# A change to a kernel

A Trainium2 kernel in raw Bass. Each change is traced through the code before it is run; then its result is given, and at the end why.

## The inputs

From the reference program:

~~~python
D_MODEL = 1024
BATCH = 1
SEQ = 256
DEPTH = 2
GRID_W = 64
CTX_LEN = 256
Q_BLOCK = 128
ROPE_BASE = 10000.0
EPS = 1e-6
MLA_HEADS = 8
MLA_NOPE = 64
MLA_ROPE = 32
MLA_QK = MLA_NOPE + MLA_ROPE
MLA_V = 64
MLA_Q_RANK = 384
MLA_KV_RANK = 256
GQA_HEADS = 8
GQA_KV_HEADS = 2
GQA_GROUP = GQA_HEADS // GQA_KV_HEADS
GQA_DIM = 64
FOUR_GROUPS = 4
FOUR_GROUP_DIM = 128
FOUR_WIDTH = FOUR_GROUPS * FOUR_GROUP_DIM
D_FF = 2816
CONV_W = 3
N_BRANCH = 3
KV_COLS = MLA_KV_RANK + MLA_ROPE + 2 * GQA_KV_HEADS * GQA_DIM
Q_COLS = MLA_Q_RANK + GQA_HEADS * GQA_DIM
FOUR_START = KV_COLS + Q_COLS
GATE_START = FOUR_START + FOUR_WIDTH
IN_COLS = GATE_START + N_BRANCH * D_MODEL
N_MIXERS = 3
D_HEAD = 64
ROT_DIM = D_HEAD // 4
ROPE_THETA = 500000.0
PLE_DIM = 256
RMS_EPS = 1e-6
NEG_INF = -1e30
N_NORMS = 8
A_PAIRS = ((128, 1), (512, 4), (2048, 16))
A_HEADS = 8
A_BLOCK = 64
B_HEADS = 16
B_KV_HEADS = 4
B_RADIUS = 128
B_BLOCK = 128
C_HEADS = 16
NA_ROWS = 8
NA_COLS = 16
NA_QC = 16
def setup_inputs(seed=0):
    out = dict(first_inputs(seed))
    for name, value in second_inputs(seed + 1).items():
        if name != "x":
            out[name + "_2"] = value
    return out
def setup_inputs(seed=0):
    import zlib
    import numpy as np
    out = dict(_drawn_inputs(seed))
    spreads = {}
    factors = {'g_norm1': 8.0,
     'g_norm2': 5.304,
     'g_cq': 8.0,
     'g_ckv': 8.0,
     'g_qn_mla': 8.0,
     'g_kn_mla': 8.0,
     'g_qn_gqa': 8.0,
     'g_kn_gqa': 8.0,
     'conv_b': 6.952,
     'b_sink_2': 8.0,
     'norm_g_2': 8.0}
    for name, (base, spread) in spreads.items():
        noise = np.random.default_rng([zlib.crc32(name.encode()), seed]).standard_normal(out[name].shape)
        drawn = base * np.exp(spread * noise) if base else spread * noise
        out[name] = __import__('jax').numpy.asarray(drawn.astype(out[name].dtype))
    for name, factor in factors.items():
        out[name] = (out[name] * factor).astype(out[name].dtype)
    return out
~~~

## The kernel

This version passes the check below. Parts that the changes do not touch are left out, as marked.

~~~python
from contextlib import ExitStack
import numpy as np
import concourse.bass as bass
from concourse import mybir
F32 = mybir.dt.float32
F32R = mybir.dt.float32r
ALU = mybir.AluOpType
ACT = mybir.ActivationFunctionType
AX_X = mybir.AxisListType.X
P = 128
T = 256
NT = T // P
D = 1024
KD = D // P
DEPTH = 2
EPS = 1e-6
GRID_W = 64
T_COS = T // 2 + 1
MLA_H, NOPE, ROPE, MLA_V = 8, 64, 32, 64
QK = NOPE + ROPE
Q_RANK, KV_RANK = 384, 256
GQA_H, GQA_KV, DH = 8, 2, 64
FG, FD = 4, 128
# ... lines 24 to 30 left out
C_F = C_QG + GQA_H * DH
C_GATE = C_F + FG * FD
# ... lines 33 to 35 left out
A_G, A_H = 3, 8
# ... lines 37 to 40 left out
NEG = -1e30
RAW, SPLIT = 4, 4
# ... lines 43 to 50 stand in the diff
    out, at = {}, 0
    for name, n in parts:
# ... lines 53 to 75 left out
MOD_SLOTS, MOD_W = 4, 32
PIECE, IN_PIECES = 96, (3, 7, 11)
COUNTS = ("n", "u", "x", "tk", "rq", "rr", "a", "v", "pn", "sa", "sd", "sq", "nt", "ng")
class Stage:
    def __init__(self, kind, counts, before, l=None, s=None, which=None, splits=None, full=None, kc=None, units=None,
                 w=None, conv=None, name=None, heads=None, chunks=None, part=None, j=None, half=None, dup=None, wide=None, blocks=None, pad=None, mod=None):
        self.kind, self.counts = kind, counts
        self.l, self.s, self.which, self.splits, self.full, self.kc, self.units = l, s, which, splits, full, kc, units
        self.w, self.conv, self.name, self.heads, self.chunks, self.part = w, conv, name, heads, chunks, part
        self.j, self.half, self.dup, self.wide, self.blocks, self.pad, self.mod = j, half, dup, wide, blocks, pad, mod
        (self.n, self.u, self.x, self.tk, self.rq, self.rr, self.a, self.v, self.pn, self.sa, self.sd,
         self.sq, self.nt, self.ng) = (before[k] for k in COUNTS)
def plan():
    out = []
    def add(kind, n=0, u=0, x=0, tk=0, rq=0, rr=0, a=0, v=0, pn=0, sa=0, sd=0, sq=0, nt=0, ng=0, **args):
        out.append((kind, dict(n=n, u=u, x=x, tk=tk, rq=rq, rr=rr, a=a, v=v, pn=pn, sa=sa, sd=sd, sq=sq, nt=nt, ng=ng), args))
    def gemm(kind, units, kc, **args):
        add(kind, n=units * len(slot_shapes(kc)), u=units, kc=kc, units=units, **args)
    def attend(name, heads, blocks, s, mod=None):
# ... lines 95 to 183 left out
    stages, before = [], dict.fromkeys(COUNTS, 0)
    for kind, counts, args in out:
        stages.append(Stage(kind, counts, before, **args))
        before = {k: before[k] + counts[k] for k in COUNTS}
# ... lines 188 to 194 stand in the diff
    return [st.tk + per * s + j for j in range(per)]
def turn_order(dup):
    if dup:
        return [(0, 0), (0, 1), (1, 0), (1, 1), (1, 2), (1, 3), (0, 2), (0, 3)] + [(1, c) for c in range(4, B_H // 2)]
    return [(q, g * A_H // 2 + c) for c in range(A_H // 2) for q in (1, 0) for g in range(A_G)]
# ... lines 200 to 206 stand in the diff
        shapes[-1:] = [1, 1]
# ... lines 208 to 210 left out
    if st.kind not in ("gates", "up") or st.units < 2 * PAIRS:
# ... lines 212 to 217 left out
def rounds(st, j, i, h, ring, lead=0):
    per = len(slot_shapes(st.kc))
    return i * (PAIRS * per // ring) + ((st.n + lead + j * per + h) // ring + 1)
def over_units(eng, st, body, chain=None, steps=0):
# ... lines 222 to 241 left out
def wait_count(eng, sem, value):
    if not isinstance(value, int) or value > 0:
        eng.wait_ge(sem, value)
# ... lines 245 to 252 left out
        self.eng, self.sem, self.n, self.extra = eng, sem, 0, 0
# ... lines 254 to 258 left out
STAGES, TOTAL = plan()
def build(nc, dram, out):
    with ExitStack() as ctx:
        def sem(name):
            return ctx.enter_context(nc.semaphore(name))
        def sb(name, shape):
            return ctx.enter_context(nc.sbuf_tensor(name, shape, F32))
        raw = sb("raw", [P, RAW, SK, SN])
# ... lines 267 to 275 left out
        ssq = sb("ssq", [P, 2, 4])
        rs = sb("rs", [P, 2, 16])
# ... lines 278 to 286 stand in the diff
            made = []
            for name, offset, shape, dt in tensors:
                with ExitStack() as lay:
                    if offset:
                        lay.enter_context(nc.sbuf_tensor(f"before_{name}", [P, offset], F32))
# ... lines 292 to 304 stand in the diff
        hhi, rhi, probT1 = region(KD * T + LINES - SHIFT, [("hhi", 0, [P, KD, T], F32R), ("rhi", LINES - SHIFT, [P, KD, T], F32R),
                                                   ("probT1", 0, [P, KD, T], F32)])
        probT = [probT0, probT1]
        pp = sb("pp", [P, 3072])
# ... lines 309 to 321 stand in the diff
             ("b1_qgT", o1["qgT"], [P, GQA_H // 2, T], F32),
             ("b1_gT", o1["gT"], [P, 24, T], F32),
             ("b1_kT", o1["kT"], [P, MLA_H, 2 * T], F32),
             ("b1_kgT", o1["kgT"], [P, GQA_KV, 2 * T], F32),
# ... lines 326 to 332 stand in the diff
             ("b2_qkvB", 4096, [P, NT, W_B], F32),
             ("b2_kdup", 8192, [P, NT, B_KV, 2, DH], F32),
# ... lines 335 to 352 left out
        diag = {2: pp[:, 2 * KD * P:3 * KD * P], 5: xn[:, 0, :]}
        kdup1 = sil.reshape([P, 2 * T])[:, :].rearrange("p (t k e d) -> p t k e d", t=NT, e=2, d=DH)
# ... lines 355 to 361 stand in the diff
        dft_t = const("cs", NT * T).rearrange("p (t n) -> p t n", t=NT)
        rope_tab = {"m": (const("cm", NT * 16), const("sm", NT * 16), 16),
# ... lines 364 to 369 left out
        G0 = [ctx.enter_context(nc.psum_tensor(f"G{b}", [P, SN], F32)) for b in range(2)]
        S = ctx.enter_context(nc.psum_tensor("S", [P, 4 * SN], F32))
        TB = [ctx.enter_context(nc.psum_tensor(f"TB{b}", [P, SN], F32)) for b in range(2)]
# ... lines 373 to 377 left out
        lo_done = [sem(f"lo{r}_done") for r in range(SPLIT)]
        bank_done = [sem("bank0_done"), sem("bank1_done")]
        bank_free = [sem("bank0_free"), sem("bank1_free")]
        extra_done = [sem("extra0_done"), sem("extra1_done")]
        tr_done = [sem("tr0_done"), sem("tr1_done")]
        tr_free = [sem("tr0_free"), sem("tr1_free")]
# ... lines 384 to 401 left out
        rows_ready = sem("rows_ready")
# ... lines 403 to 408 stand in the diff
        four_hi = sem("four_hi")
# ... lines 410 to 416 left out
        flo_done = sem("flo_done")
# ... lines 418 to 439 left out
        pair_done = sem("pair_done")
# ... lines 441 to 456 left out
        def rows_base(st):
            full = st.full if st.kind in ("prep", "ctrans", "heads") else st.s == LAT or st.l < DEPTH - 1
            return 0 if full else C_ASIDE
        def inside(st):
            return inner(STAGES[STAGES.index(st) - 1]) is st
        def modulation(st, c):
# ... lines 463 to 468 stand in the diff
            c0 = (first + count - 1 - i) * SN
            return dram["w_mod"][l].rearrange("(c p) n -> p c n", p=P)[:, :, c0:c0 + SN]
        def mods_needed(st):
# ... lines 472 to 477 stand in the diff
            last = max(st.mod[3])
# ... lines 479 to 511 left out
        def split_weights(st, j, i, k, on_slot, which=None):
# ... lines 513 to 520 left out
        def over_chunks(eng, st, split, before, between, after, chain=None, steps=0):
# ... lines 522 to 576 left out
        def turned(st):
            outs = []
            if st.kind == "ctrans":
                outs = [(unsplit[:, c, :], col(f"gc{st.l}", c), None) for c in range(5 if st.full else 2)]
            elif st.kind == "gqat":
                keys = slice(st.s * T, (st.s + 1) * T)
                outs = [(kgT[:, g, keys], None, None) for g in range(GQA_KV)]
                if st.full:
                    outs += [(qgT[:, c, :], None, None) for c in range(GQA_H // 2)]
            elif st.kind == "mlat":
# ... lines 587 to 593 stand in the diff
        def prob_banks(st, s):
            to = probT[s // 2 % 2]
            nb, t = st.blocks, s % 2
# ... lines 597 to 600 left out
        def before(st, kind):
            return [z for z in STAGES[:STAGES.index(st)] if z.kind == kind][-1]
# ... lines 603 to 606 left out
        def split_kv(copy, st, k, b):
            src = acc(st, k, b).rearrange("p (h d) -> p h d", h=4)
            keys = kcat[:, b, k * 4 * QK:(k + 1) * 4 * QK].rearrange("p (h d) -> p h d", h=4)
# ... lines 610 to 613 left out
        def _(sp):
            def source(st, k, h):
# ... lines 616 to 622 left out
                elif st.kind == "ukv":
                    w, c0, n = dram["w_ukv"][st.l], k * SN, SN
# ... lines 625 to 631 stand in the diff
                        w = w[idx]
                    c0, n = column_unit(st, k) * SN, SN
# ... lines 634 to 638 left out
            sp.dma_start(cols[:, :], dram["cols"]).then_inc(ld_cols, 16)
            def load_mod(st, i):
                g = mod_base[st] + i
                wait_count(sp, mod_used, g - 1)
                src = mod_source(st, i)
# ... lines 644 to 653 left out
            def load_unit(st, k, j, i):
                per = len(slot_shapes(st.kc))
                for h in range(per):
                    n0 = st.n + j * per + h
                    r = n0 % RAW
                    wait_count(sp, lo_done[(n0 - RAW) % SPLIT], rounds(st, j, i, h, SPLIT, -RAW))
                    src, kc, n = source(st, k, h)
                    dst = raw[:, r, 0:kc, 0:n]
                    if st.kind == "up":
                        two = [(dst[:, :, a * n // 2:(a + 1) * n // 2], src[:, :, a]) for a in range(2)]
                    elif kc == 2:
                        two = [(dst[:, c], src[:, c]) for c in range(2)]
                    else:
                        two = [(dst[:, 0, z], src[:, 0, z]) for z in (slice(0, n // 2), slice(n // 2, n))]
                    for d_, s_ in two:
                        sp.dma_start(d_, s_).then_inc(slot_full[r], 16)
            sp.wait_ge(raw_set, 1)
            for st in STAGES:
                def load_gain():
                    if st is gains[0]:
                        sp.wait_ge(gtb_free, 1)
                    else:
                        before = gains[gains.index(st) - 1]
                        wait_units(sp, bank_free, before.u + before.units)
                    sp.dma_start(gtB[:, :], dram["norm_g_2"][st.l][st.j:st.j + 1].partition_broadcast(P))\
# ... lines 679 to 689 stand in the diff
                    load_gain()
                def load(k, j, i):
# ... lines 692 to 704 left out
        def _(pe):
# ... lines 706 to 856 left out
            def transposes(q, blocks, parts=P):
                b = q % 2
                if q >= 2:
                    pe.wait_ge(tr_free[b], q // 2)
                for n, blk in enumerate(blocks):
                    tr = pe.transpose(TB[b][0:parts, n * P:(n + 1) * P], blk, ident)
                tr.then_inc(tr_done[b], 1)
            def turn_heads(st, n0, n1):
                src, w = (qkvB, 0) if st.dup else (qkvA, A_G * A_H * DH)
                for n in range(n0, n1):
                    blks = []
                    for q, c in turn_order(st.dup)[2 * n:2 * n + 2]:
                        for t in range(NT):
                            if not q and st.dup:
                                blks.append(kdupB[:, t, c].rearrange("p e d -> p (e d)"))
                            else:
                                blks.append(src[:, t, (0 if q else w) + c * P:(0 if q else w) + (c + 1) * P])
# ... lines 874 to 895 stand in the diff
                                           kT2[lo, g * A_H // 2 + c, rows_q if g else slice(0, T)]) for g in range(A_G)])
                    if s >= 2:
                        pe.wait_ge(exp_done, 2 * (st.a + s - 1))
                    at_ = [(2 * (s % 2) + j) * SN for j in range(2)]
                    for both in zip(*parts):
                        for j, (q, k) in enumerate(both):
                            w = k.shape[-1]
                            mm = pe.matmul(S[:, at_[j]:at_[j] + w], q, k, start=True, stop=True, skip_group_check=True)
# ... lines 904 to 910 stand in the diff
                        transposes(q, blocks[z * SN // P:(z + 1) * SN // P])
                def values(s):
                    name, c, _ = pairs_[s // 2]
                    t, p = s % 2, s // 2
                    G, turned_ = value_bank(st, p), probT[p % 2]
                    for q in turn_banks(st, s):
                        pe.wait_ge(tr_free[q % 2], q // 2 + 1)
                    pe.wait_ge(rden_ready, st.a + s + 1)
# ... lines 919 to 928 stand in the diff
                            if name == "mla":
                                v = v1[:, z, h, :]
# ... lines 931 to 938 left out
                            mm = pe.matmul(G[j * DH:(j + 1) * DH, rows_q], v, turned_[:, j * nb + z, rows_q],
                                           start=z == 0, stop=z == nb - 1, skip_group_check=True)
                    if t == 1:
                        mm.then_inc(pair_done, 1)
                branches = STAGES[STAGES.index(st) + 1]
                wait_units(pe, bank_free, st.u)
                for s in range(n + VALUE_LAG):
                    if heads2 and s in (2, 4):
                        ready = heads2.counts["tk"] if s == 4 else 2 if heads2.dup else 2 * A_G
                        wait_transposed(pe, tr_free, heads2.tk + ready)
                    if s < n:
# ... lines 950 to 955 stand in the diff
                        mod_unit(st, st.mod[3].index(s))
# ... lines 957 to 963 left out
            for st in STAGES:
# ... lines 965 to 1003 left out
                elif st.kind == "four1":
                    for b in range(2):
                        c0 = C_F + (2 * st.part + b) * FD
                        wait_count(pe, bank_free[b], st.u + 1 - PAIRS)
                        for t in range(NT):
                            mm = pe.matmul(acc(st, 0, b)[:, 0:T], qkv1[:, t, c0:c0 + FD], dft_t[:, t, :], start=t == 0, stop=t == NT - 1)
                        mm.then_inc(extra_done[b], 1)
                elif st.kind == "four2":
                    for g in range(FG):
                        b = g % 2
                        wait_count(pe, bank_free[b], st.u + g // 2 + 1 - PAIRS)
                        pe.matmul(acc(st, g // 2, b)[:, 0:T_COS], const("cd", FD), spectrum[g][:, 0:T_COS], start=True, stop=True,
# ... lines 1016 to 1027 stand in the diff
                    turn_heads(st, 0, TURNED[st.dup][0])
                    wait_transposed(pe, tr_free, st.tk + TURNED[st.dup][0])
# ... lines 1030 to 1052 left out
        def _(act):
# ... lines 1054 to 1085 left out
            def evac(q, parts):
                act.wait_ge(tr_done[0], q // 2 + 1)
                for src, dst, scale, bias in parts:
                    if scale is None:
                        ins = act.copy(dst, src)
                    elif bias is None:
                        ins = act.activation(dst, src, ACT.Copy, scale=scale)
                    else:
                        ins = act.activation(dst, src, ACT.Identity, scale=scale, bias=bias)
                ins.then_inc(tr_free[0], 1)
# ... lines 1096 to 1111 left out
            act.wait_ge(mod_used, mods[0].mod[2])
            for n in range(LEAD - 1):
                hi_part(act, n, n, n // RAW + 1, n // SPLIT + 1)
            for st in STAGES:
# ... lines 1116 to 1122 stand in the diff
                            act.activation(warm[:, :], ident[:, 0:1], ACT.Exp)
                        if split:
                            act.wait_ge(tr_free[0], q // 2 + 1)
# ... lines 1126 to 1134 left out
                if st.kind == "norm2":
                    for c in range(KD):
# ... lines 1137 to 1144 left out
                        if by_residue(st):
                            src, dst = by_token(src), by_class(dst)
# ... lines 1147 to 1153 left out
                elif st.kind == "in":
                    def rows_in(k, j, i):
# ... lines 1156 to 1158 left out
                        act.copy(qkv1[:, 0, base + c0:base + c1], acc(st, j, 0)[:, 0:c1 - c0]).then_inc(bank_free[0], 1)
                        if k == 0 and early(st):
                            act.wait_ge(bank_free[1], st.u + 1)
                            for t in range(NT):
# ... lines 1163 to 1168 stand in the diff
                            for z, (c0, n) in enumerate(((0, KV_RANK), (C_CQ, Q_RANK))):
                                if t or z:
# ... lines 1171 to 1202 left out
                elif st.kind == "four2":
                    for g in range(FG):
                        act.wait_ge(extra_done[g % 2], st.x + g // 2 + 1)
                        act.copy(fourAB[:, g, T:], acc(st, g // 2, g % 2)[:, 0:T]).then_inc(bank_free[g % 2], 1)
                    for g in range(FG):
                        act.wait_ge(four_sums, 3 * (FG * fours.index(st) + g + 1))
                        act.copy(oThi1[:, 8 + g, :], spectrum[g]).then_inc(four_hi, 1)
                elif st.kind == "attn":
                    if st.name == "own":
                        act.activation(warm[:, :], ident[:, 0:1], ACT.Exp)
                    pairs_ = head_pairs(st)
# ... lines 1214 to 1219 stand in the diff
                        act.wait_ge(pair_done, pair0 + p + 1)
                        act.copy(osum[:, 2 + p % 2, :], value_bank(st, p)[:, T:2 * T]).then_inc(rden_spread, 1)
# ... lines 1222 to 1227 stand in the diff
                            spread((s - VALUE_LAG - 2) // 2)
# ... lines 1229 to 1232 left out
                        if s < n:
                            act.wait_ge(max_done, g + 1)
                            if s >= 3:
                                for q in turn_banks(st, s - 3):
                                    act.wait_ge(tr_done[q % 2], q // 2 + 1)
# ... lines 1238 to 1249 stand in the diff
                                    p = (s - TURN_LAG) // 2
                                    if p >= 2:
                                        act.wait_ge(pair_done, pair0 + p - 1)
                                    evac(q, parts)
                        if st.mod:
                            if VALUE_LAG + 2 < s < n + VALUE_LAG + 2 and s % 2 == 1:
                                sums_hi((s - VALUE_LAG - 3) // 2)
                            for h in [h for h, step_ in enumerate(lead_steps(st, n)) if step_ == s]:
                                act.wait_ge(mod_used, mod_base[st] + st.mod[2])
# ... lines 1259 to 1364 left out
        def _(dve):
# ... lines 1366 to 1387 left out
            def evac(q, parts):
                dve.wait_ge(tr_done[1], q // 2 + 1)
                for src, dst, scale, bias in parts:
                    if scale is None:
                        ins = dve.tensor_copy(dst, src)
                    elif bias is None:
                        ins = dve.tensor_scalar(dst, src, scale, None, ALU.mult)
                    else:
                        ins = dve.tensor_scalar(dst, src, scale, bias, ALU.mult, ALU.add)
                ins.then_inc(tr_free[1], 1)
# ... lines 1398 to 1402 left out
            def per_head(ap, d):
                return ap.unsqueeze(2).to_broadcast([P, ap.shape[-1], d])
# ... lines 1405 to 1612 left out
            for st in STAGES:
                if st.counts["u"]:
                    wait_units(dve, bank_free, st.u)
                if st.kind == "norm" and not inside(st):
# ... lines 1617 to 1627 left out
                    for n in range(KD // 2):
                        if st.which == "2" and n == 2:
                            slot = STAGES[STAGES.index(st) + 1].n + LEAD - 1
                            lo_part(dve, slot, slot, None, None)
                        split_chunks(st, n)
# ... lines 1633 to 1639 stand in the diff
                            dve.wait_ge(tr_free[1], q // 2 + 1)
                            split_operand(st, *split[q])
                if st.kind == "norm2":
                    for c in range(KD):
                        if st in seams:
                            post = STAGES[STAGES.index(st) - 1]
                            if c == 0:
                                dve.wait_ge(turned_done, st.nt + KD // 2)
                                dve.wait_ge(rows_ready, st.rr - 3)
# ... lines 1649 to 1710 left out
                elif st.kind == "uq":
                    def q_rows(k, j, i):
                        bank(st, 1, k)
                        dve.tensor_copy(qcat[:, 1, k * 4 * QK:(k + 1) * 4 * QK], acc(st, j, 1)[:, 0:4 * QK]).then_inc(bank_free[1], 1)
                    units(st, q_rows)
                elif st.kind == "gates":
                    rows_work = head_rows(before(st, "heads")) if st.part else prep_rows(before(st, "prep"))
                    def lo_and_rows(n0, *slot):
# ... lines 1719 to 1724 stand in the diff
                    dve.wait_ge(extra_done[1], st.x + 1)
                    dve.tensor_copy(spectrum[2 * st.part + 1], acc(st, 0, 1)[:, 0:T]).then_inc(bank_free[1], 1)
                elif st.kind == "four2":
                    for g in range(FG):
                        dve.wait_ge(bank_free[g % 2], st.u + g // 2 + 1)
                        even, odd, whole = fourAB[:, g, T:T + T_COS], fourAB[:, g, T + T_COS:], spectrum[g]
                        dve.tensor_tensor(whole[:, 1:T_COS - 1], even[:, 1:T_COS - 1], odd, ALU.subtract).then_inc(four_sums, 1)
                        dve.tensor_tensor(whole[:, T_COS:], even[:, T_COS - 2:0:-1], odd[:, ::-1], ALU.add).then_inc(four_sums, 1)
                        dve.tensor_copy(whole[:, 0:T_COS:T_COS - 1], even[:, 0:T_COS:T_COS - 1]).then_inc(four_sums, 1)
                    for g in range(FG):
                        dve.wait_ge(four_hi, FG * fours.index(st) + g + 1)
                        dve.tensor_tensor(oTlo1[:, lo_at(8 + g), :], spectrum[g], oThi1[:, 8 + g, :].bitcast(F32),
                                          ALU.subtract).then_inc(opnd_dve, 1)
                elif st.kind == "attn":
                    pairs_ = head_pairs(st)
# ... lines 1740 to 1748 stand in the diff
                            out_, o, r = by_token(out_), by_class(o), by_class(r)
                        dve.wait_ge(rden_spread, pair0 + p + 1)
# ... lines 1751 to 1753 left out
                    for s in range(n + VALUE_LAG + 2):
                        if st.mod and s >= VALUE_LAG + 2 and s % 2 == 0:
                            weighted((s - VALUE_LAG - 2) // 2)
                        if s < n:
# ... lines 1758 to 1763 left out
                            else:
# ... lines 1765 to 1775 left out
                                dve.tensor_scalar(nmx[:, m:m + 2], nmx[:, m:m + 2], -float(DH) ** -0.5, None, ALU.mult).then_inc(max_done, 1)
                        if heads2 and s < 4:
# ... lines 1778 to 1788 stand in the diff
                                    p = (s - TURN_LAG) // 2
                                    if p >= 2:
                                        dve.wait_ge(pair_done, pair0 + p - 1)
# ... lines 1792 to 1806 left out
                elif st.kind == "br":
                    if st.part:
                        gate_matrix(gates[[z.u > st.u for z in gates].index(True)])
                    def merge(n, j, i):
                        k = n + 2 * st.part
                        for b in range(2):
# ... lines 1813 to 1819 stand in the diff
                                continue
                            tmp = scratch[:, b * SN:(b + 1) * SN].rearrange("p (m t) -> p m t", m=2)
                            dve.tensor_tensor(tmp, src, g, ALU.mult).then_inc(bank_free[b], 1)
# ... lines 1823 to 1984 left out
        def _(pool):
            def minus(out_, x, hi):
                return pool.tensor_tensor(out_, x, hi.bitcast(F32), ALU.subtract)
# ... lines 1988 to 1990 left out
            for st in STAGES:
# ... lines 1992 to 2009 left out
                if st.counts["n"]:
# ... lines 2011 to 2033 left out
                    else:
# ... lines 2035 to 2040 stand in the diff
                if st.kind == "br" and st.part:
                    chunks = [(2 * z, 2 * z + 2) for z in range(4)]
                else:
                    chunks = [c for q, c in parts_of(st).items() if q % 2 == 0]
                for z, (c0, c1) in enumerate(chunks):
                    pool.wait_ge(opnd_hi, st.sa + z + 1)
                    hi, lo_ = (w[:, c0:c1, :] for w in operand(st))
                    minus(lo_, unsplit[:, c0:c1, :], hi).then_inc(opnd_lo, 1)
# ... lines 2049 to 2074 left out
    parts = [np.eye(P), tiles(np.concatenate([ct[:, :T_COS], s_t[:, 1:T_COS - 1]], 1)), cd, sd, tiles(cm), tiles(sm_), tiles(cg), tiles(sg),
             tiles(np.cos(ang)), tiles(np.sin(ang)), tiles(np.cos(ang)[token]), tiles(np.sin(ang)[token])]
# ... lines 2077 to 2080 left out
    own = [np.concatenate([v[t * P:(t + 1) * P, t * P:(t + 1) * P] for t in range(NT)]) for v in spread]
# ... lines 2082 to 2111 left out
    dram = {k: nc.dram_tensor("in_" + k, v.shape, mybir.dt.from_np(v.dtype), kind="ExternalInput").ap()
            for k, v in arrays.items()}
# ... lines 2114 to 2117 left out
~~~

## The check

Each version is built for the chip and then run in the instruction-level simulator with its race detector on. The run must end, and the outputs must be finite and agree with the reference within bounds. A version can fail by a data race, a semaphore race, a deadlock, NaN or inf, wrong values, a read of memory that it has not written, or a refusal by the build. The simulator fills memory that was never written with NaN and refuses most reads of bytes that still belong to an earlier tile.

## Change 1, to the kernel above

~~~diff
--- before.py
+++ after.py
@@ -43,8 +43,12 @@
 SK, SN = 2, 512
 TURN_LAG, VALUE_LAG = 3, 4
 TURNED = (3, 5, 7, 9, 12), (2, 3, 4, 5, 6)
+WOVEN = (0, 2, 5, 8)
+EARLY = len(WOVEN) - 1
+SPLIT_AT, SPLITS = 5, 2 + MLA_H
 LEAD = 3
 LINES, SHIFT = 64, 16
+RDEN = 4
 PAIRS = 3
 CTX, LAT = 0, 1
 def offsets(parts):
@@ -188,7 +192,7 @@
     return stages, before
 def head_pairs(st):
     if st.name == "own":
-        return [("mla", c, c) for c in range(MLA_H // 2)] + [("gqa", c, MLA_H // 2 + c) for c in range(GQA_H // 2)]
+        return [("gqa", c, c) for c in range(GQA_H // 2)] + [("mla", c, GQA_H // 2 + c) for c in range(MLA_H // 2)]
     return [(st.name, c, c) for c in range(st.heads // 2)]
 def turn_banks(st, s):
     per = st.blocks * 2 * P // SN
@@ -200,7 +204,7 @@
 def column_unit(st, k):
     return (k + 2) % 3 if st.kind == "qkv" and st.units == 3 else k
 def lo_at(c):
-    return 2 * c if c < 4 else c + 4 if c < 8 else 2 * (c - 8) + 1
+    return c if c < 4 else 4 + 2 * (c - 4) if c < 8 else 5 + 2 * (c - 8)
 def slot_shapes(kc):
     shapes = [min(SK, kc - k) for k in range(0, kc, SK)]
     if kc == NF:
@@ -278,9 +282,7 @@
         mhalf = sb("mhalf", [P, 16])
         nmx = sb("nmx", [P, 8])
         den = sb("den", [P, 16])
-        rden = sb("rden", [P, 16])
         cbuf = sb("cbuf", [P, 2, 2, T])
-        sil = sb("sil", [P, 2, T])
         fprod = sb("fprod", [P, 2, T])
         spectra = sb("spectra", [P, 2, T])
         def region(size, tensors):
@@ -292,13 +294,15 @@
                     made.append(lay.enter_context(nc.sbuf_tensor(name, shape, dt)))
             sb(f"region_{tensors[0][0]}", [P, size])
             return made
+        sil, qst1 = region(2 * T, [("sil", 0, [P, 2, T], F32), ("qst1", 0, [P, 2, T], F32R)])
         half = SPLIT * SK * SN
         whi, wlo, modw = region(2 * half, [
             ("whi", 0, [P, SPLIT, SK, SN], F32R), ("wlo", half, [P, SPLIT, SK, SN], F32R),
             ("modw", 0, [P, 2 * MOD_SLOTS, SK, SN], F32)])
-        xn, gtB, crT, av, rsB, diag2, junk = region(3 * D, [
+        xn, gtB, crT, av, rsB, diag2, kghi, qghi, kst1, junk = region(3 * D, [
             ("xn", 0, [P, NT, D], F32), ("gtB", NT * D, [P, D], F32), ("crT", 0, [P, 2, 5, T], F32R),
             ("av", 0, [P, 2, 2, T], F32), ("rsB", 4 * T, [P, T], F32), ("diag2", 5 * T, [P, NT, P], F32),
+            ("kghi", 0, [P, 4 * T], F32R), ("qghi", 7 * T, [P, GQA_H // 2, T], F32R), ("kst1", 7 * T, [P, 4 * T], F32R),
             ("junk", 6 * T, [P, 2, T], F32)])
         ybuf, hlo, rlo, probT0 = region(KD * T + SHIFT, [("ybuf", SHIFT, [P, NT, D], F32), ("hlo", SHIFT, [P, KD, T], F32R),
                                                          ("rlo", 0, [P, KD, T], F32R), ("probT0", 0, [P, KD, T], F32)])
@@ -309,13 +313,13 @@
         qcat, kcat = (pp[:, z * 1536:(z + 1) * 1536].rearrange("p (e n) -> p e n", e=2) for z in range(2))
         prob = pp[:, :].rearrange("p (z e n) -> p z e n", z=3, e=2)
         unsplit = pp[:, :].rearrange("p (c t) -> p c t", t=T)
-        sizes = [("qkv", NT * C_GATE), ("qT", MLA_H * T), ("qgT", GQA_H // 2 * T), ("gT", 24 * T), ("kT", MLA_H * 2 * T),
+        sizes = [("qkv", NT * C_GATE), ("qgT", GQA_H // 2 * T), ("qT", MLA_H * T), ("gT", 24 * T), ("kT", MLA_H * 2 * T),
                  ("kgT", GQA_KV * 2 * T), ("v", 2 * NT * MLA_H * MLA_V), ("vg", 2 * NT * GQA_KV * DH)]
         o1, n1 = offsets(sizes)
         W_A, W_B = 3 * A_G * A_H * DH, (B_H + 2 * B_KV) * DH
         sizes = [("qkv", NT * W_A), ("qT", 12 * T), ("kT", 12 * T), ("sm", 4 * 513), ("mask", N_MASK + N_ORDER), ("pT", DEPTH * 2 * T)]
         o2, n2 = offsets(sizes)
-        (qkv1, qT1, qgT, gT, kT1, kgT, v1, vg, oThi1, oTlo1, fThi1, fTlo1,
+        (qkv1, qT1, qgT, gT, kT1, kgT, v1, vg, oThi1, oTlo1, kst0, qst0, qlo, klo, qglo, kglo, fThi1, fTlo1,
          qkvA, qkvB, kdupB, sgate, sgained, qT2, kT2, sm, mask, order, pT, phi, plo, oThi2, oTlo2, fThi2, fTlo2) = region(max(n1, n2), [
              ("b1_qkv", 0, [P, NT, C_GATE], F32),
              ("b1_qT", o1["qT"], [P, MLA_H, T], F32),
@@ -326,7 +330,13 @@
              ("b1_v", o1["v"], [P, 2 * NT, MLA_H, MLA_V], F32),
              ("b1_vg", o1["vg"], [P, 2 * NT, GQA_KV, DH], F32),
              ("b1_ohi", SHIFT, [P, 12, T], F32R),
-             ("b1_olo", o1["qT"] + SHIFT - LINES, [P, 12, T], F32R),
+             ("b1_olo", o1["qgT"] + SHIFT - LINES, [P, 12, T], F32R),
+             ("b1_kst", SHIFT + 8 * T, [P, 4 * T], F32R),
+             ("b1_qst", SHIFT + 12 * T, [P, 2, T], F32R),
+             ("b1_qlo", o1["qT"], [P, MLA_H, T], F32R),
+             ("b1_klo", o1["kT"], [P, MLA_H, 2 * T], F32R),
+             ("b1_qglo", o1["qgT"], [P, GQA_H // 2, T], F32R),
+             ("b1_kglo", o1["kgT"], [P, GQA_KV, 2 * T], F32R),
              ("b1_fhi", o1["gT"], [P, NF, T], F32R),
              ("b1_flo", 0, [P, NF, T], F32R),
              ("b2_qkvA", 0, [P, NT, W_A], F32),
@@ -355,7 +365,9 @@
         scratch = cbuf.reshape([P, 4 * T])
         osum = scratch[:, :].rearrange("p (z t) -> p z t", z=4)
         squared = xn[:, 0, :]
-        modsum = fprod.reshape([P, 2 * T])[:, :]
+        modsum = sil.reshape([P, 2 * T])[:, :]
+        rden = fprod.reshape([P, 2 * T])[:, :].rearrange("p (z n) -> p z n", z=RDEN)
+        kst, qst = (kst0, kst1), (qst0, qst1)
         def const(name, n):
             return consts[:, CONSTS[name]:CONSTS[name] + n]
         ident = const("ident", P)
@@ -403,6 +415,8 @@
         s_done = sem("s_done")
         max_done = sem("max_done")
         exp_done = sem("exp_done")
+        qk_hi = sem("qk_hi")
+        qk_lo = sem("qk_lo")
         rden_ready = sem("rden_ready")
         rden_spread = sem("rden_spread")
         four_sums = sem("four_sums")
@@ -463,6 +477,7 @@
             w = int(st.which) - 1
             return amul[:, st.l, w, c, st.s:st.s + 1], modT[:, st.l, 3 * w * KD + c, st.s:st.s + 1]
         mods = [st for st in STAGES if st.mod]
+        owns = [st for st in STAGES if st.name == "own"]
         mod_base = {st: sum(z.mod[2] for z in mods[:n]) for n, st in enumerate(mods)}
         def mod_source(st, i):
             l, first, count, _ = st.mod
@@ -472,6 +487,27 @@
             return 2 * st.l + int(st.which)
         def follows_mod(st):
             return st.kind == "gates" and st.part == 1
+        def woven(st):
+            return st.kind == "mlat" and st.full
+        def own_of(st):
+            return next(z for z in STAGES[STAGES.index(st):] if z.kind == "attn")
+        def splits_before(st):
+            return SPLITS * owns.index(st)
+        def key_halves(to, st):
+            if st.s == LAT:
+                return to[:, :].rearrange("p (e n) -> p e n", e=2), None
+            both = to[:, :].rearrange("p (z e n) -> p z e n", z=2, e=2)
+            return both[:, 0], both[:, 1]
+        def shared_halves(st):
+            hi, lo = key_halves(kghi, st)
+            return kgT[:, :, 0:st.blocks * P], hi, kglo[:, :, :] if lo is None else lo
+        def pair_halves(st, m):
+            hi, lo = key_halves(kst[m % 2], st)
+            own = slice(2 * m, 2 * m + 2)
+            keys = kT1[0:QK, own, 0:st.blocks * P], hi[0:QK], klo[0:QK, own, :] if lo is None else lo[0:QK]
+            return keys, (qT1[0:QK, own, :], qst[m % 2][0:QK], qlo[0:QK, own, :])
+        def prob_of(st, s):
+            return raw[:, s, :, :] if st.mod and s < EARLY else prob[:, s % 3]
         def value_bank(st, p):
             return G0[0] if st.mod else G0[p % 2]
         def lead_steps(st, n):
@@ -587,7 +623,8 @@
                 keys = slice(st.s * T, (st.s + 1) * T)
                 outs = [(kT1[:, h, keys], None, None) for h in range(MLA_H)]
                 if st.full:
-                    outs += [(qT1[:, h, :], None, None) for h in range(MLA_H)]
+                    outs = [(to, None, None) for h in range(0, MLA_H, 2)
+                            for to in (kT1[:, h, keys], kT1[:, h + 1, keys], qT1[:, h, :], qT1[:, h + 1, :])]
             elif st.kind == "qkt":
                 outs = [((qT2 if q else kT2)[:, c, :], None, None) for q, c in turn_order(st.dup)]
             return [(st.tk + n // 2, pick(st.tk + n // 2, outs[n:n + 2])) for n in range(0, len(outs), 2)]
@@ -625,7 +662,7 @@
                 elif st.kind == "uq":
                     w, c0, n = dram["w_uq"][st.l], k * 4 * QK, 4 * QK
                 elif st.kind == "br":
-                    w, c0, n = dram[("w_br_mla", "w_br_gqa", "w_four")[st.part + k // 2]][st.l], (k % 2) * SN, SN
+                    w, c0, n = dram[("w_br_gqa", "w_br_mla", "w_four")[st.part + k // 2]][st.l], (k % 2) * SN, SN
                 else:
                     w = dram[st.w[0]]
                     for idx in st.w[1:]:
@@ -679,11 +716,14 @@
                       .then_inc(gain_loaded, 16)
                 if st.kind == "attn" and st.mod:
                     ahead = STAGES[STAGES.index(st) + 1]
-                    for k in range(ahead.units):
-                        load_unit(ahead, k, k, 0)
                     sp.wait_ge(bank_done[1], st.n)
                     for i in range(st.mod[2]):
                         load_mod(st, i)
+                    for s in range(EARLY):
+                        for q in turn_banks(st, s):
+                            sp.wait_ge(tr_done[q % 2], q // 2 + 1)
+                    for k in range(ahead.units):
+                        load_unit(ahead, k, k, 0)
                 if not st.counts["n"]:
                     continue
                 if st.kind == "wo2" or st.kind == "down" and not st.conv:
@@ -874,22 +914,48 @@
                     if st.dup and n == st.counts["tk"] - 2:
                         pe.wait_ge(rows_ready, st.rr)
                     transposes(st.tk + n, blks)
+            def turn_latent(st, n0, n1):
+                for n in range(n0, n1):
+                    src, h0 = ((kcat, qcat)[n % 2], 2 * (n // 2)) if st.full else (kcat, 2 * n)
+                    transposes(st.tk + n, [src[:, t, h * QK:(h + 1) * QK] for h in (h0, h0 + 1) for t in range(NT)], QK)
             def attention(st):
                 pairs_ = head_pairs(st)
                 nb, n = st.blocks, 2 * len(pairs_)
                 heads2 = before(st, "qkt") if st.name != "own" else None
+                mlat = before(st, "mlat") if st.name == "own" else None
+                def own_scores(s):
+                    name, c, _ = pairs_[s // 2]
+                    rows_q = slice(s % 2 * P, (s % 2 + 1) * P)
+                    if s % 2 == 0 and (s == 0 or name == "mla"):
+                        pe.wait_ge(qk_lo, splits_before(st) + 2 + (2 * c + 2 if name == "mla" else 0))
+                    if s >= 2:
+                        pe.wait_ge(exp_done, 2 * (st.a + s - 1))
+                    if name == "gqa":
+                        _, k_hi, k_lo = shared_halves(st)
+                        g = 2 * c // (GQA_H // GQA_KV)
+                        heads = [(qghi[lo, c, rows_q], qglo[lo, c, rows_q], k_hi[lo, g], k_lo[lo, g])
+                                 for lo in (slice(0, DH), slice(DH, 2 * DH))]
+                        order_ = [(j, z) for z in range(3) for j in range(2)]
+                    else:
+                        (_, k_hi, k_lo), (_, q_hi, q_lo) = pair_halves(st, c)
+                        heads = [(q_hi[:, j, rows_q], q_lo[:, j, rows_q], k_hi[:, j], k_lo[:, j]) for j in range(2)]
+                        order_ = [(j, z) for j in range(2) for z in range(3)]
+                    for j, z in order_:
+                        q_hi_, q_lo_, k_hi_, k_lo_ = heads[j]
+                        q, k = ((q_hi_, k_hi_), (q_hi_, k_lo_), (q_lo_, k_hi_))[z]
+                        s0 = (2 * (s % 2) + j) * SN
+                        mm = pe.matmul(S[:, s0:s0 + nb * P], q, k, start=z == 0, stop=z == 2, skip_group_check=True)
+                    mm.then_inc(s_done, 1)
                 def scores(s):
+                    if st.name == "own":
+                        own_scores(s)
+                        return
                     name, c, _ = pairs_[s // 2]
                     rows_q = slice(s % 2 * P, (s % 2 + 1) * P)
                     parts = []
                     for j in range(2):
                         lo = slice(j * DH, (j + 1) * DH)
-                        if name == "mla":
-                            h = 2 * c + j
-                            parts.append([(qT1[0:QK, h, rows_q], kT1[0:QK, h, 0:nb * P])])
-                        elif name == "gqa":
-                            parts.append([(qgT[lo, c, rows_q], kgT[lo, 2 * c // (GQA_H // GQA_KV), 0:nb * P])])
-                        elif name == "b":
+                        if name == "b":
                             parts.append([(qT2[lo, c, rows_q], kT2[lo, 2 * c // (B_H // B_KV), :])])
                         else:
                             parts.append([(qT2[lo, g * A_H // 2 + c, rows_q],
@@ -904,7 +970,7 @@
                             at_[j] += w
                     mm.then_inc(s_done, 1)
                 def turn(s):
-                    blocks = [prob[:, s % 3, j, c * P:(c + 1) * P] for j in range(2) for c in range(nb)]
+                    blocks = [prob_of(st, s)[:, j, c * P:(c + 1) * P] for j in range(2) for c in range(nb)]
                     banks = turn_banks(st, s)
                     for z, q in enumerate(banks):
                         pe.wait_ge(exp_done, 2 * (st.a + s) + (2 if len(banks) == 1 else z + 1))
@@ -919,10 +985,8 @@
                     if t == 0:
                         wait_count(pe, pair_free, st.a // 2 + p - (0 if st.mod else 1))
                     rows_q = slice(t * P, (t + 1) * P)
-                    m = (st.a + s) % 8 * 2
-                    for j in range(2):
-                        pe.matmul(G[j * DH:(j + 1) * DH, T + t * P:T + (t + 1) * P],
-                                  rden[:, m + j:m + j + 1].to_broadcast([P, DH]), ident, start=True, stop=True, skip_group_check=True)
+                    pe.matmul(G[:, T + t * P:T + (t + 1) * P], rden[:, (st.a + s) % RDEN, :], ident,
+                              start=True, stop=True, is_transpose=True, skip_group_check=True)
                     for z in range(nb):
                         for j in range(2):
                             h = 2 * c + j
@@ -950,6 +1014,10 @@
                         scores(s)
                     if heads2 and s < 4:
                         turn_heads(heads2, *TURNED[heads2.dup][s:s + 2])
+                    if mlat and s < EARLY:
+                        if s == 0:
+                            pe.wait_ge(rows_ready, mlat.rr)
+                        turn_latent(mlat, *WOVEN[s:s + 2])
                     if TURN_LAG <= s < n + TURN_LAG:
                         turn(s - TURN_LAG)
                     if st.mod and s in st.mod[3]:
@@ -1016,12 +1084,9 @@
                                   skip_group_check=True)
                         pe.matmul(acc(st, g // 2, b)[:, T_COS:T], const("sd", FD), spectrum[g][:, T_COS:], start=True, stop=True,
                                   skip_group_check=True).then_inc(extra_done[b], 1)
-                elif st.kind == "mlat":
+                elif st.kind == "mlat" and not woven(st):
                     pe.wait_ge(rows_ready, st.rr)
-                    for n in range(st.counts["tk"]):
-                        src = kcat if n < 4 else qcat
-                        h0 = 2 * (n % 4)
-                        transposes(st.tk + n, [src[:, t, h * QK:(h + 1) * QK] for h in (h0, h0 + 1) for t in range(NT)], QK)
+                    turn_latent(st, 0, st.counts["tk"])
                     wait_transposed(pe, tr_free, st.tk + st.counts["tk"])
                 elif st.kind == "qkt":
                     pe.wait_ge(rows_ready, st.rr - 2 if st.dup else st.rr)
@@ -1116,7 +1181,7 @@
                 if st.counts["u"]:
                     wait_units(act, bank_free, st.u)
                 split = parts_of(st)
-                for q, parts in turned(st)[:TURNED[st.dup][0] if st.kind == "qkt" else None]:
+                for q, parts in turned(st)[:TURNED[st.dup][0] if st.kind == "qkt" else 0 if woven(st) else None]:
                     if q % 2 == 0:
                         evac(q, parts)
                         if st.kind == "qkt" and q == st.tk:
@@ -1163,6 +1228,14 @@
                                 row_squares(early(st), t)
                     units(st, rows_in)
                 elif st.kind == "gates":
+                    if st.part:
+                        own, uq, gqat = own_of(st), before(st, "uq"), before(st, "gqat")
+                        act.wait_ge(bank_done[1], uq.n + uq.counts["n"])
+                        for q in range(gqat.tk, gqat.tk + gqat.counts["tk"]):
+                            act.wait_ge(tr_free[q % 2], q // 2 + 1)
+                        keys, k_hi, _ = shared_halves(own)
+                        act.copy(k_hi, keys).then_inc(qk_hi, 1)
+                        act.copy(qghi[:, :, :], qgT[:, :, :]).then_inc(qk_hi, 1)
                     prep = before(st, "prep")
                     if prep in shared and st.part == 0:
                         for t in range(NT):
@@ -1214,6 +1287,7 @@
                     width, n = st.blocks * P, 2 * len(pairs_)
                     scale = 1.0 if st.name == "own" else DH ** -0.5
                     heads2 = before(st, "qkt") if st.name != "own" else None
+                    mlat = before(st, "mlat") if st.name == "own" else None
                     hi = operand(st)[0]
                     pair0 = st.a // 2
                     def spread(p):
@@ -1222,6 +1296,14 @@
                     def sums_hi(p):
                         act.wait_ge(pair_free, pair0 + p + 1)
                         act.copy(hi[:, pairs_[p][2], :], osum[:, p % 2, :]).then_inc(opnd_hi, 1)
+                    def pair_hi(m):
+                        for q in (mlat.tk + 2 * m, mlat.tk + 2 * m + 1):
+                            act.wait_ge(tr_free[q % 2], q // 2 + 1)
+                        for x, to, _ in pair_halves(st, m):
+                            act.copy(to, x).then_inc(qk_hi, 1)
+                    if st.mod:
+                        for r in range(SPLIT):
+                            wait_count(act, lo_done[r], (st.n - r + SPLIT - 1) // SPLIT)
                     for s in range(n + VALUE_LAG + 4):
                         g = st.a + s
                         if st.mod and s >= VALUE_LAG + 2 and s % 2 == 0 and s < n + VALUE_LAG + 2:
@@ -1238,12 +1320,18 @@
                             for j in range(2):
                                 if st.name == "own":
                                     s0 = (2 * (s % 2) + j) * SN
-                                    src, dst = S[:, s0:s0 + width], prob[:, s % 3, j, 0:width]
+                                    src, dst = S[:, s0:s0 + width], prob_of(st, s)[:, j, 0:width]
                                 else:
                                     w = width + (st.name == "b")
-                                    src, dst = sm[:, s % 2, j, 0:w], prob[:, s % 3, j, 0:w]
+                                    src, dst = sm[:, s % 2, j, 0:w], prob_of(st, s)[:, j, 0:w]
                                 act.activation(dst, src, ACT.Exp, scale=scale, bias=nmx[:, g % 4 * 2 + j:g % 4 * 2 + j + 1],
                                                accum_out=den[:, g % 8 * 2 + j:g % 8 * 2 + j + 1]).then_inc(exp_done, 1)
+                        if mlat and s < EARLY:
+                            for q, parts in turned(mlat)[slice(*WOVEN[s:s + 2])]:
+                                if q % 2 == 0:
+                                    evac(q, parts)
+                        if mlat and s >= SPLIT_AT and (s - SPLIT_AT) % 2 == 0 and s - SPLIT_AT < MLA_H:
+                            pair_hi((s - SPLIT_AT) // 2)
                         if TURN_LAG <= s < n + TURN_LAG:
                             for q, parts in prob_banks(st, s - TURN_LAG):
                                 if q % 2 == 0:
@@ -1633,7 +1721,7 @@
                         if st is norms[0] and n + 1 < LEAD:
                             lo_part(dve, n + 1, n + 1, None, None)
                 split = parts_of(st)
-                for q, parts in turned(st) if st.kind != "qkt" else turned(st)[1:TURNED[0][0] * (1 - st.dup)]:
+                for q, parts in [] if woven(st) else turned(st) if st.kind != "qkt" else turned(st)[1:TURNED[0][0] * (1 - st.dup)]:
                     if q % 2 == 1:
                         evac(q, parts)
                         if split:
@@ -1719,6 +1807,12 @@
                         lo_part(dve, n0, *slot)
                         next(rows_work, None)
                     over_units(dve, st, lambda k, j, i: split_weights(st, j, i, k, lo_and_rows))
+                    if st.part:
+                        own = own_of(st)
+                        keys, k_hi, k_lo = shared_halves(own)
+                        for z, (x, hi, to) in enumerate(((keys, k_hi, k_lo), (qgT[:, :, :], qghi[:, :, :], qglo[:, :, :]))):
+                            dve.wait_ge(qk_hi, splits_before(own) + z + 1)
+                            dve.tensor_tensor(to, x, hi.bitcast(F32), ALU.subtract).then_inc(qk_lo, 1)
                     for _ in rows_work:
                         pass
                 elif st.kind == "four1":
@@ -1740,9 +1834,11 @@
                     width, n = st.blocks * P, 2 * len(pairs_)
                     banks_ = S.reshape([P, 4, SN])
                     heads2 = before(st, "qkt") if st.name != "own" else None
+                    mlat = before(st, "mlat") if st.name == "own" else None
                     if st.name == "a":
                         dve.wait_ge(ld_mask, 48)
                     pair0 = st.a // 2
+                    dve.wait_ge(flo_done, 2 + st.v)
                     def weighted(p):
                         out_, o, r = osum[:, p % 2, :], value_bank(st, p)[:, 0:T], osum[:, 2 + p % 2, :]
                         if st.name == "a":
@@ -1778,11 +1874,18 @@
                             for q, parts in turned(heads2)[slice(*TURNED[heads2.dup][s:s + 2])]:
                                 if q % 2 == 1:
                                     evac(q, parts)
+                        if mlat and s < EARLY:
+                            for q, parts in turned(mlat)[slice(*WOVEN[s:s + 2])]:
+                                if q % 2 == 1:
+                                    evac(q, parts)
                         if 2 <= s < n + 2:
                             g = st.a + s - 2
                             m = slice(g % 8 * 2, g % 8 * 2 + 2)
                             dve.wait_ge(exp_done, 2 * g + 2)
-                            dve.reciprocal(rden[:, m], den[:, m]).then_inc(rden_ready, 1)
+                            if s >= 2 + RDEN:
+                                dve.wait_ge(pair_done, (g - RDEN) // 2 + 1)
+                            dve.reciprocal(rden[:, g % RDEN, :].rearrange("p (e d) -> p e d", e=2), per_head(den[:, m], DH))\
+                               .then_inc(rden_ready, 1)
                         if TURN_LAG <= s < n + TURN_LAG:
                             for q, parts in prob_banks(st, s - TURN_LAG):
                                 if q % 2 == 1:
@@ -1813,7 +1916,8 @@
                             bank(st, b, n)
                             m = (k % 2) * 4 + 2 * b
                             src = acc(st, j, b).rearrange("p (m t) -> p m t", m=2)
-                            g = gT[:, (k // 2) * KD + m:(k // 2) * KD + m + 2, :]
+                            gate = (1, 0, 2)[k // 2] * KD + m
+                            g = gT[:, gate:gate + 2, :]
                             y = yT[:, m:m + 2, :]
                             if k < 2:
                                 dve.tensor_tensor(y, src, g, ALU.mult).then_inc(bank_free[b], 1)
@@ -2035,6 +2139,10 @@
                         over_units(pool, st, unit)
                 if st.kind == "attn":
                     for p, (_, _, c) in enumerate(head_pairs(st)):
+                        if st.name == "own" and p < MLA_H // 2:
+                            for z, (x, hi, to) in enumerate(pair_halves(st, p)):
+                                pool.wait_ge(qk_hi, splits_before(st) + 2 + 2 * p + z + 1)
+                                minus(to, x, hi).then_inc(qk_lo, 1)
                         hi, lo_ = operand(st)
                         pool.wait_ge(opnd_hi, st.sa + p + 1)
                         minus(lo_[:, lo_at(c) if st.name == "own" else c, :], osum[:, p % 2, :], hi[:, c, :]).then_inc(opnd_lo, 1)
~~~

### Trace

1. Hunks in order.
- Constants WOVEN, EARLY, SPLIT_AT, SPLITS, RDEN.
- `head_pairs`: gqa is now 0..3, mla 4..7. `lo_at` is remapped.
- `rden` leaves its own buffer for `fprod`. `sil` becomes a region shared with `qst1`. `modsum` moves from `fprod` to `sil`.
- `kghi`, `qghi`, `kst1` join the xn region. `qgT` now precedes `qT`, and `kst0`, `qst0` and in-place lo views are added.
- Semaphores `qk_hi`, `qk_lo`, and helper functions.
- The `mlat` turn order is woven. Branch weights are permuted.
- SP loads the `br` units after the mod loads and after the early turns.
- PE: `turn_latent`, `own_scores`, and a transpose of `rden`.
- ACT, DVE and Pool: splits, woven evacuations, a new `flo_done` wait, 64-wide reciprocals, and gate order (1, 0, 2).

2. Head order. gqa outputs go to hi chunks 0..3. `br` part 0 loads index 0, now w_br_gqa; part 1 loads indices 1 and 2, w_br_mla and w_four. The gate is (1,0,2)[k//2], which gives gqa gate 1, mla gate 0, four gate 2. These agree.

3. Low halves. `oTlo1` starts 48 elements before `qgT`, where 4T of `qgT` and 8T of `qT` follow. The gqa pair c writes slot c, over query chunk c and a tail of c-1. The mla pair p writes slot 4+2p, over head 2p and the tail of 2p-1. Each write follows that pair's `opnd_hi`, so those queries have been consumed. Four takes slots 5, 7, 9, 11, so every slot is used once.

4. Does `rden` get overwritten early? 4 × 128 = 512 words, exactly `fprod`. At s=6, g=a+4 reuses slot a%4 and waits `pair_done` ≥ a//2+1. PE raises that in values(1), iteration 5. At s=8 it is pair 1, from PE iteration 7, whose `rden_ready` a+4 came at DVE s=5. Under mod, values(2) at PE iteration 6 needs weighted(0), which DVE runs first at s=6. No cycle appears, and the last trip, s=17, needs pair 5 (PE iteration 15).

5. The PE transpose. `rden` is [128,128] fp32, with columns 0..63 equal to head 0's reciprocal. The output puts head j on partitions 64j..64j+63 with tokens along the free dimension, like the removed broadcasts. The Trainium skill's PSUM page says `first_mm` clears bits over a whole bank per quadrant, but no partial sum is open in G then: each value group starts after the transpose. The j groups occupy different quadrants. This is sound.

6. `own_scores`. Each head accumulates hi·hi, hi·lo, lo·hi with start on z=0. The interleaved gqa heads write different banks (2(s%2)+j), so row tiles 0 and 64 do not share one. Reuse waits on `exp_done`.

7. `qk_hi`/`qk_lo` counts. Two from `gates` and two per mla pair give 10 = SPLITS. mla c waits +4, +6, +8, +10. Pool at pair p waits hi +2+2p+z+1, matching ACT's keys-then-query order. Pool's pair 2 split sits behind `opnd_hi` of pair 1, given under mod at ACT s=9, before PE's scores(12). This closes.

8. Woven transposes. `turn_latent` runs n=0..1, 2..4, 5..7, and the destinations alternate key pair, query pair, as `(kcat, qcat)[n % 2]`. Evacuations follow exp (ACT) and max (DVE) of the same s, and PE issues scores(s) first, so no wait cycles. Could exps destroy kcat and qcat in `pp`? With mod, s<3 goes to `raw`. At s=3 ACT first waits `max_done`, which follows scores(3), issued after the last latent transpose; the skill's TensorE page says MATMULs complete in program order. Whether every own stage carries mod is in left-out plan lines.

9. `raw`. ACT waits all `lo_done[r]` for slots below `st.n`, and SP waits `tr_done` of the first three turns before reloading. Both directions are ordered. `lead_steps` waits for the mod units, which load first.

10. Staging reuse. `kst1` covers 7T..11T, the bytes of `qghi`. ACT's pair_hi(1) at s=7 comes after max_done(7), hence after the last gqa score. pair_hi(2) at s=9 follows scores 8 and 9 of pair 0. pair_hi(3) at s=11 likewise. `kst0` at 2064..3088 and `qst0` at 3088..3600 lie in spent `qkv1` columns past hi chunks 0..7, if four1 ran earlier, as the old overlap of hi chunks 5..7 with four columns already required.

11. `sil`. `qst1` has offset 0 and size 512: all of `sil`. `modsum = sil.reshape([P, 2 * T])[:, :]` is the same 512 words. Are the two live together? ACT writes `qst1` in `pair_hi(1)` at s=7; Pool and PE read it until scores(11). pair_hi(3) rewrites it at s=11, and it is read until scores(15). Meanwhile `if st.mod and s in st.mod[3]` runs `mod_unit` during this same loop, whose banked result needs a place in SBUF. `modsum` is the buffer named for it; it was in `fprod`, and was moved exactly because `rden` now lives there through the attention. `qk_hi`, `qk_lo`, `exp_done` and `s_done` order qst1's own users, and none of their printed waits mentions a modulation sum. The wait `dve.wait_ge(flo_done, 2 + st.v)` covers earlier feed-forward work.

12. The left-out lines hold `modsum`'s writer and the steps in `st.mod[3]`. If every step fell before s=7 with its reads finished, there would be no meeting. Against that, each unit is [P, 8, 512] fp32, 2 MiB, with SP holding two at a time by `wait_count(sp, mod_used, g - 1)`. The hint `last = max(st.mod[3])` in the lead computation places weight preparation after the final step, so the steps probably spread over the 16 trips. A printed line separating the two was not found.

13. Other exposed spots. `kghi` (0..4T) overlaps `squared` and `av`, and is written at the start of gates part 1. The wait `bank_done[1]` covers `uq` reading `crT`; whether the head rows still use `squared` is left out. In-place `kglo`/`klo` for the latent stream destroy the context keys only after the context stream has used its separate copies, provided it runs first. The value 2+`st.v` of `flo_done` cannot be checked.

14. Weighing. Semaphore counts, bank use and the arithmetic close. The riskiest new access is ACT's write of `qst1` over `modsum` in a mod attention: both are active in that loop and no printed line orders them. If the steps overlap s=7..15, a write by one engine meets another's reads unordered. The forecast is a data race, held with moderate confidence because the `modsum` accesses themselves are not printed.

Verdict before the run: it fails with a data race (chance of passing: 45 in 100).

### Result

The version passed the check. It also gave the right result on a Trainium2 chip.

## Why change 1 passed

A near version deadlocked:

~~~text
DeadlockException: Deadlock detected!
simulate(): machine quiescent with 20 timeline(s) still parked — deadlock:
  core 0 I-20208: parked on SemWait { wait: SyncWait { sync_type: semaphore, id: 112, ant_name: Some("bank1_free"), wait_mode: sem_ge_imm, wait_value: Some(18), wait_reg: None }, receive_overhead_ns: 8 }
  core 0 I-258: parked on SemWait { wait: SyncWait { sync_type: semaphore, id: 174, ant_name: Some("mod_used"), wait_mode: sem_ge_imm, wait_value: Some(5), wait_reg: None }, receive_overhead_ns: 0 }
[cut]
~~~

From that version to this one:

~~~diff
--- before.py
+++ after.py
@@ -478,4 +478,5 @@
             return amul[:, st.l, w, c, st.s:st.s + 1], modT[:, st.l, 3 * w * KD + c, st.s:st.s + 1]
         mods = [st for st in STAGES if st.mod]
+        owns = [st for st in STAGES if st.name == "own"]
         mod_base = {st: sum(z.mod[2] for z in mods[:n]) for n, st in enumerate(mods)}
         def mod_source(st, i):
@@ -492,5 +493,5 @@
             return next(z for z in STAGES[STAGES.index(st):] if z.kind == "attn")
         def splits_before(st):
-            return SPLITS * mods.index(st)
+            return SPLITS * owns.index(st)
         def key_halves(to, st):
             if st.s == LAT:
~~~

The change is most exposed in its absolute counts for `qk_hi` and `qk_lo`. Each own attention adds ten to both: two in `gates` part 1, then two for each of four mla pairs. The base must therefore count own stages only, and `return SPLITS * owns.index(st)`, with `owns` filtered by `st.name == "own"`, does that.

The near version used `mods.index(st)`. `mods` holds every stage with `st.mod`. It built, so every own stage looked up was in `mods`; a missing one would raise an error. An index too small would let waits pass early, while one too large asks for increments that nobody supplies. The deadlock fits the second case: a stage in `mods` that is not own precedes some own stage, so its waits stand ten or more too high. That plan is left out, and the message's printed part names `bank1_free` at 18 and `mod_used` at 5, not `qk_hi` or `qk_lo`. They are likely downstream of a parked split wait.

The rule comes from the code: a wait's base must equal the sum of what earlier stages increment. The run found no race on `sil`; the lines ordering it are not printed.

The trace in hindsight. Steps 11, 12 and 14 went wrong. "the steps probably spread over the 16 trips" turned an unprinted schedule into a race: no access of `modsum` and no value of `st.mod[3]` was shown, so an overlap with `qst1` was assumed, not found. The run does not support it.

Step 7 checked the ten per stage, but no step checked the base `SPLITS * owns.index(st)`, where the near version failed; comparing it with who increments `qk_hi` was possible before the run.

Step 10 placed `kst0` at 2064..3088 but missed that this is exactly `oThi1` chunks 8..11, the four outputs. Printed code closes that: `oTlo1[:, lo_at(8 + g), :]` lies over `qT` heads, so a sound four2 has to follow the attention.

Step 8 left open whether every own stage has `mod`; the near version's successful `mods.index(st)` settles it for those stages.

To carry over. When a cumulative semaphore's wait base is computed from a stage's position in a list, check that the list holds exactly one stage for each set of increments that the base counts. Do not call shared bytes a race when neither the accesses nor their times are printed.
